# A change to a kernel

A Trainium2 kernel in raw Bass. Each change is traced through the code before it is run; then its result is given, and at the end why.

## The inputs

From the reference program:

~~~python
D_MODEL = 1024
BATCH = 1
SEQ = 1024
DEPTH = 2
DEC_BATCH = 8
DEC_SEQ = 4
PAST_LEN = 2048
PAGE_SIZE = 128
HEAD_DIM = 64
A_HEADS = 4
A_KV_HEADS = 2
IDX_HEADS = 4
IDX_DIM = 64
TOPK_MAX = 256
Q_BLOCK = 128
B_HEADS = 4
B_DK = 64
B_DV = 64
C_HEADS = 4
C_PATTERNS = ((128, 1), (512, 4), (2048, 16))
C_MAX_WINDOW = 2048
D_HEADS = 4
RET_DECAY_BASE = 5.0
ROPE_BASE = 10000.0
LIN_CHUNK = 64
N_BUCKETS = 32
MAX_DISTANCE = 2048
D_FF = -(-8 * D_MODEL // (3 * 256)) * 256
EPS = 1e-6
NEG_BIG = -1e30
F_FLOOR = 1e-30
D_IN = sum(w for _, w in IN_SPLITS)
MIX_WIDTH = (A_HEADS + C_HEADS + D_HEADS) * HEAD_DIM + B_HEADS * B_DV
kernel_name = 'hymba_style_dsa_hgrn2_dilated_retention_step'
F32 = jnp.float32
_drawn_inputs = setup_inputs
def setup_inputs(seed: int = 0) -> dict:
    key = jax.random.key(seed)
    ks = jax.random.split(key, 20)
    n_pages = PAST_LEN // PAGE_SIZE
    n_used = DEC_BATCH * n_pages
    n_pool = n_used + (n_used + 3) // 4
    c_buf = min(C_MAX_WINDOW, PAST_LEN)
    nrm = lambda k, shape, s: s * jax.random.normal(k, shape, F32)
    page_table = jax.random.permutation(ks[7], n_pool)[:n_used].reshape(DEC_BATCH, n_pages).astype(jnp.int32)
    return {
        'x_prompt': nrm(ks[0], (BATCH, SEQ, D_MODEL), 1.0),
        'x_sample': nrm(ks[1], (DEC_BATCH, DEC_SEQ, D_MODEL), 1.0),
        'cache_a_kv': nrm(ks[2], (DEPTH, n_pool, PAGE_SIZE, 2, A_KV_HEADS, HEAD_DIM), 1.0),
        'cache_a_kidx': nrm(ks[3], (DEPTH, n_pool, PAGE_SIZE, IDX_DIM), 1.0),
        'cache_c_kv': nrm(ks[4], (DEPTH, DEC_BATCH, c_buf, 2, C_HEADS, HEAD_DIM), 1.0),
        'state_hgrn': nrm(ks[5], (DEPTH, DEC_BATCH, B_HEADS, B_DK, B_DV), 1.0),
        'state_ret': nrm(ks[6], (DEPTH, DEC_BATCH, D_HEADS, HEAD_DIM, HEAD_DIM), 1.0),
        'page_table': page_table,
        'norm_mix': 1.0 + nrm(ks[8], (DEPTH, D_MODEL), 0.05),
        'w_in': nrm(ks[9], (DEPTH, D_MODEL, D_IN), D_MODEL ** -0.5),
        'hgrn_lb_logits': nrm(ks[10], (DEPTH, B_HEADS * B_DK), 1.0),
        'hgrn_norm': 1.0 + nrm(ks[11], (DEPTH, B_DV), 0.05),
        'rel_bias': nrm(ks[12], (N_BUCKETS, A_HEADS + C_HEADS), 0.1),
        'w_out': nrm(ks[13], (DEPTH, MIX_WIDTH, D_MODEL), MIX_WIDTH ** -0.5),
        'norm_ffn': 1.0 + nrm(ks[14], (DEPTH, D_MODEL), 0.05),
        'w_gate': nrm(ks[15], (DEPTH, D_MODEL, D_FF), D_MODEL ** -0.5),
        'w_up': nrm(ks[16], (DEPTH, D_MODEL, D_FF), D_MODEL ** -0.5),
        'w_down': nrm(ks[17], (DEPTH, D_FF, D_MODEL), D_FF ** -0.5),
        'norm_final': 1.0 + nrm(ks[18], (D_MODEL,), 0.05),
    }
def setup_inputs(seed=0):
    import zlib
    import numpy as np
    out = dict(_drawn_inputs(seed))
    spreads = {}
    factors = {'rel_bias': 4.374}
    for name, (base, spread) in spreads.items():
        noise = np.random.default_rng([zlib.crc32(name.encode()), seed]).standard_normal(out[name].shape)
        drawn = base * np.exp(spread * noise) if base else spread * noise
        out[name] = jnp.asarray(drawn.astype(out[name].dtype))
    for name, factor in factors.items():
        out[name] = (out[name] * factor).astype(out[name].dtype)
    return out
~~~

## The kernel

This version passes the check below. Parts that the changes do not touch are left out, as marked.

~~~python
from contextlib import ExitStack
import math
import numpy as np
import concourse.bass as bass
from concourse import mybir
F32 = mybir.dt.float32
F32R = mybir.dt.float32r
BF16 = mybir.dt.bfloat16
U32 = mybir.dt.uint32
I32 = mybir.dt.int32
ALU = mybir.AluOpType
ACT = mybir.ActivationFunctionType
AX = mybir.AxisListType.X
P = 128
# ... lines 15 to 18 left out
NS = NB * NT
TT = SEQ + NS
KR = D // P
NCH, CW = 3, TT // 3
# ... lines 23 to 35 left out
SLOT = 8 * 132
NSLOT = 4
J_A, J_B, J_CV, J_C, J_D, J_OUT, J_GU = 0, 7, 15, 17, 21, 29, 37
PART = 6
NPART, LASTR = FR // PART, FR % PART
PJ = 2 * PART + KR
NJOBS = J_GU + NPART * PJ + 2 * LASTR + KR
_c = [0]
def _take(n):
    _c[0] += n
    return _c[0] - n
C_ONES, C_BD, C_ROT = _take(P), _take(P), _take(P)
C_LM = _take(8 * P)
C_ID = C_LM
C_QD, C_KD = _take(2 * P), _take(2 * P)
C_QDS, C_KDS = _take(2 * NT), _take(2 * NT)
C_EBD = _take(2 * 16)
C_REP = _take(P)
C_TOK = _take(NS)
C_TRI = _take(P)
C_SEQM = _take(NS)
C_NM = _take(NB)
C_BITF = _take(32)
NCONST = _c[0]
DECAYS = H * (P + NS)
# ... lines 61 to 67 stand in the diff
HALF = PAST // 2
KB = [WKEY, MIX, 14848]
SP, SPT = 10560, 12672
LOG = [10560, SC]
PTB = [14656, SC + 4096]
OSB = [QZA, SC + 6144]
BIAS = [[WKEY, SS], [0, 2048]]
PAIRS = [((0, 2), (1, 3)), ((0, 1), (2, 3))]
FIRST, TIES = FLAGS + 2100, WORK - 1536
QF, KG, TB, ATT_B, ATT_D = AQ, AQ + 2 * TT, WKEY, 12672, AQ
ZB = AQ
TW = [0, 528, 264, 128, 64, 32, 16, 8]
KT = SC
ST, SIN, VB, KTS, ATS = KT + 2048, KT + 3072, KT + 4096, KT + 6144, KT + 6400
# ... lines 82 to 88 stand in the diff
HNH, HDH = 8448, 16896
HDL = HDH + PART * TT
WH = HDL + PART * TT
SIL = WH + NSLOT * 1024
HT = SIL + 3 * CW
INIT = 16896
SCO = [0, 384, 896, 1536, 2304, 3200]
def build(nc, xT, wjobs, gains, consts, bits_u, ropet, decays, onehot, linemask, relb, lblog, ptab,
          ikT, kT_pool, v_pool, ckT, cv, sh, sr,
          yT, akT, aikT, avP, avS, ckTo, cvP, cvS, hgP, hgS, rtP, rtS):
    ctx = ExitStack()
    with ctx:
        def sb(name, shape, dt=F32, stack=ctx):
            return stack.enter_context(nc.sbuf_tensor(name, shape, dt))
        with ExitStack() as once:
            Hn = sb("Hn", [P, KR, TT], F32, once)
            WS = sb("WS", [P, NSLOT, SLOT], F32, once)
            U = sb("U", [P, WORK], F32, once)
        HnR = sb("HnR", [P, KR, TT], F32R)
        WSR = sb("WSR", [P, NSLOT, SLOT], F32R)
        sb("U_0", [P, HNH])
        HNHR = sb("HNHR", [P, KR, TT], F32R)
        HDHR = sb("HDHR", [P, PART * TT], F32R)
        HDLR = sb("HDLR", [P, PART * TT], F32R)
        WHR = sb("WHR", [P, NSLOT, 1024], F32R)
# ... lines 114 to 125 left out
        PS = ctx.enter_context(nc.psum_tensor("PS", [P, 8, 512], F32))
# ... lines 127 to 132 left out
        dval = nc.dram_tensor("dval", (P, 2, 9 * P), F32, kind="Internal").ap()
# ... lines 134 to 147 left out
        vq_in = {n: ctx.enter_context(nc.semaphore(f"vq_in{n}")) for n in (0, 3, 5, 7)}
        w_in = [ctx.enter_context(nc.semaphore(f"w_in{i}")) for i in range(NSLOT)]
        layer_sems = []
        def sem(name):
            s = ctx.enter_context(nc.semaphore(name))
            layer_sems.append(s)
            return s
        nrm_sq, nrm_acc, nrm_sum, nrm_inv, nrm_done = map(
            sem, ("nrm_sq", "nrm_acc", "nrm_sum", "nrm_inv", "nrm_done"))
        pj_ps, pj_ev = sem("pj_ps"), sem("pj_ev")
        pd_ps, pd_ev, pd_in = sem("pd_ps"), sem("pd_ev"), sem("pd_in")
        pd_st = [sem(f"pd_st{i}") for i in range(3)]
        out_dma, x_out, x_in = sem("out_dma"), sem("x_out"), sem("x_in")
        sc_ps, sc_relu, sc_acc = sem("sc_ps"), sem("sc_relu"), sem("sc_acc")
        iqz0, iqz = sem("iqz0"), sem("iqz")
        ik_in = [sem(f"ik_in{i}") for i in range(NB)]
        ss_ps, ss_relu, ss_wsel, ss_sum, ss_done = map(sem, ("ss_ps", "ss_relu", "ss_wsel", "ss_sum", "ss_done"))
        bi_in = [sem("bi_in0"), sem("bi_in1")]
        at_qk, at_add, at_exp, at_rc, at_tr, at_pt, at_pv, at_rb, at_mix = map(
            sem, ("at_qk", "at_add", "at_exp", "at_rc", "at_tr", "at_pt", "at_pv", "at_rb", "at_mix"))
        qz0, qz = sem("qz0"), sem("qz")
        kp_in = [sem("kp_in0"), sem("kp_in1"), sem("kp_in2")]
# ... lines 170 to 176 stand in the diff
            sem, ("g_qf", "g_z", "g_att", "g_msk", "g_msa", "g_sat"))
        g_ready, g_tr, g_kn, g_kv, g_s, g_in, g_vb = map(
            sem, ("g_ready", "g_tr", "g_kn", "g_kv", "g_s", "g_in", "g_vb"))
        g_sin, g_skv, g_sst, g_o, g_sq, g_mean, g_cen, g_inv, g_gate, g_mix = map(
            sem, ("g_sin", "g_skv", "g_sst", "g_o", "g_sq", "g_mean", "g_cen", "g_inv", "g_gate", "g_mix"))
        gu_ps, gu_silu, gu_h = sem("gu_ps"), sem("gu_silu"), sem("gu_h")
        w_split, dn_ps, dn_add = sem("w_split"), sem("dn_ps"), sem("dn_add")
        sbias_in = sem("sbias_in")
        def cst(c, n):
            return CT[:, c:c + n]
        ident = cst(C_ID, P)
        def rows(base, n):
            return U[:, base:base + n * TT].rearrange("p (r t) -> p r t", t=TT)
        aq, iq, br, cr = rows(AQ, 3), rows(IQ, 3), rows(BR, 6), rows(CR, 4)
        na = U[:, AV:AV + 9 * 132].rearrange("p (i c) -> p i c", c=132)
        ncv = U[:, CV:CV + 9 * 256].rearrange("p (i c) -> p i c", c=256)
        nbi = U[:, BI:BI + 9 * 256].rearrange("p (i c) -> p i c", c=256)
        dr, zd = Hn[:, 0:6, :], rows(ZD, 4)
        ndv = Hn[:, 6:8, :].rearrange("p r t -> p (r t)")[:, 0:2048].rearrange("p (i c) -> p i c", c=256)
        vown = (nbi[0:NS, 8, :], U[0:NS, DOWN:DOWN + 256])
        mixall = rows(MIX, KR)
        mixa, mixb, mixc, mixd = (mixall[:, 2 * m:2 * m + 2, :] for m in range(4))
        kld, qed = Hn[:, 0:2, :], Hn[:, 2:4, :]
        scs = [U[:, SC + SCO[i - 2]:SC + SCO[i - 2] + (i + 1) * P] for i in range(2, TILES)]
        ss = U[0:NS, SS:SS + SW]
        def bc(ap, axis, n):
            dims = [list(q) for q in ap.ap]
            dims.insert(axis, [0, n])
            return bass.AP(ap.tensor, ap.offset, dims)
        def DG(u):
            return dgt[:, u % 2, :]
        MX, RS, RC = sm[:, 140:144], sm[:, 144:148], sm[:, 148:152]
        WQ = sm[:, 8:44].rearrange("p (i h) -> p i h", h=4)
        WCOL = sm[:, 44:45]
        CNT, NEED, CGT = sm[:, 45:52], sm[:, 52:59], sm[:, 59:66]
        GMIX, GFFN, HG = sm[:, 66:74], sm[:, 74:82], sm[:, 82:83]
        LB, OML, EPSC = sm[:, 83:85], sm[:, 85:87], sm[:, 90:91]
        SMX, SRS, SRC = sm[:, 87:88], sm[:, 88:89], sm[:, 89:90]
        WSEL = sm[:, 96:128]
        THR, CAND, KEEP, SGN = smu[:, 0:7], smu[:, 7:14], smu[:, 14:21], smu[:, 21:28]
        THRF, CANDF = THR.bitcast(F32), CAND.bitcast(F32)
        NRM = ((nrm_sq, nrm_acc, nrm_sum, nrm_inv, 0), (nrm_sq, nrm_acc, nrm_sum, nrm_inv, 1),
               (first_sq, first_acc, first_sum, first_inv, 0))
        NRM_AT = (0, 1, 1)
# ... lines 221 to 226 stand in the diff
        proj = []
        for r in range(3):
            proj.append((J_A + r, "T", iq[:, r, :], 128))
        proj.append((J_A + 3, "N", na, 132))
        for r in range(3):
            proj.append((J_A + 4 + r, "T", aq[:, r, :], 128))
        for r in range(6):
            proj.append((J_B + r, "T", br[:, r, :], 128))
        for r in range(2):
            proj.append((J_B + 6 + r, "N", nbi[:, :, r * P:(r + 1) * P], 128))
        for r in range(2):
            proj.append((J_CV + r, "N", ncv[:, :, r * P:(r + 1) * P], 128))
        for r in range(4):
            proj.append((J_C + r, "T", cr[:, r, :], 128))
        PI, PA, PB, PCV, PC = range(0, 4), range(4, 7), range(7, 15), range(15, 17), range(17, 21)
        PROJ_NO = {q[0]: n for n, q in enumerate(proj)}
        def ffn_place(j):
            p = min((j - J_GU) // PJ, NPART)
            return p, j - J_GU - p * PJ, PART if p < NPART else LASTR
        def job_floats(j):
            if j == J_A + 3:
                return 8 * 132
# ... lines 249 to 252 left out
        def slot_used(j):
            if j in PROJ_NO:
                return pj_ps, PROJ_NO[j] + 1
            if J_D <= j < J_OUT:
                return pd_ps, 3 * (j - J_D) + 3
            if j < J_GU:
                return wo_ps, 3 * (j - J_OUT + 1)
# ... lines 260 to 294 left out
        def pages(eng, L, pool_ap, dst, done, n, part=0):
# ... lines 296 to 304 left out
        def _(pool):
            pool.wait_ge(line_out, 16)
            pool.dma_start(btile, bass.AP(bline.tensor, 1155, [[LINE, 8], [-1, P], [1, SEQ]])).then_inc(tile_tab, 16)
            with pool.Fori(0, DEPTH) as L:
                def load(j, n):
                    if j >= NSLOT:
                        pool.wait_ge(*slot_used(j - NSLOT))
                    pool.dma_start(slot(j, n), wjobs[bass.ds(L * NJOBS + j, 1), :, 0:n].rearrange(
                        "a p n -> (a p) n")).then_inc(w_in[j % NSLOT], 16)
# ... lines 314 to 321 left out
                for j in range(NJOBS):
# ... lines 323 to 332 left out
                    elif j == J_OUT:
                        values(7)
                    load(j, job_floats(j))
                for i in range(NSLOT):
# ... lines 337 to 342 left out
        def _(sp):
# ... lines 344 to 366 left out
            with sp.Fori(0, DEPTH) as L:
# ... lines 368 to 371 left out
                def store(dst, src):
                    sp.dma_start(dst, src).then_inc(out_dma, 16)
# ... lines 374 to 395 left out
                sp.wait_ge(out_dma, 48)
# ... lines 397 to 403 left out
                    pages(sp, L, kT_pool, KB[n % 3], kp_in[n % 3], n)
                for n in (2, 1, 4, 6):
                    if n < 3:
                        sp.wait_ge(as_k, (0, 8, 6)[n])
                    else:
                        sp.wait_ge(as_v, n - 2)
                    pages(sp, L, v_pool, KB[n % 3], vp_in[n % 3], n)
                sp.wait_ge(as_v, 7)
                sp.wait_ge(tile_tab, 16)
                bias_tiles(0, 0)
                for i in range(3):
                    sp.wait_ge(pd_st[i], 16 * (STAGED.count(i) + (i > 0)))
                bias_tiles(0, 1)
                sp.dma_start(dr, dtok).then_inc(pd_in, 16)
                for r in range(2):
                    sp.dma_start(ndv[:, :, r * P:(r + 1) * P],
                                 dval[:, r, 0:8 * P].rearrange("p (i c) -> p i c", c=P)).then_inc(pd_in, 16)
                sp.wait_ge(at_mix, NU)
                sp.dma_start(U[:, SIN:SIN + 1024], lay(sh)).then_inc(st_in, 16)
                sp.wait_ge(g_sst, 1)
                store(lay(hgP), U[:, ST + 7 * P:ST + 8 * P])
                store(lay(hgS), U[:, SIN:SIN + 1024])
                sp.wait_ge(g_mix, 1)
# ... lines 427 to 438 stand in the diff
                        sp.dma_start(U[:, SIN:SIN + 1024], lay(sr)).then_inc(st_in, 16)
                    if n >= 3:
                        sp.wait_ge(as_k, NB + n - 2)
                    sp.dma_start(U[:, CB[n % 3]:CB[n % 3] + 2 * CK],
                                 ckT[bass.ds(L * NB + n, 1)].rearrange("a p n -> (a p) n")).then_inc(kp_in[n % 3], 16)
                for n in range(NB):
                    if n < 3:
                        sp.wait_ge(as_k, NB + (7, 8, 8)[n])
                    else:
                        sp.wait_ge(as_v, NB + n - 2)
                    sp.dma_start(U[:, CB[n % 3]:CB[n % 3] + 2 * CK],
                                 cv[bass.ds(L * NB + n, 1)].rearrange("a p n -> (a p) n")).then_inc(vp_in[n % 3], 16)
                sp.wait_ge(out_dma, 144)
                sp.wait_ge(as_mix, 2)
                sp.dma_start(X, xres).then_inc(x_in, 16)
                sp.wait_ge(g_sst, 2)
                store(lay(rtP), U[:, ST + 7 * P:ST + 8 * P])
                store(lay(rtS), U[:, SIN:SIN + 1024])
                sp.wait_ge(out_dma, 176)
                sp.wait_ge(layer_done, 4 * (L + 1))
                sp.sem_inc(scrap, 1)
                sp.sem_clear(range(layer_sems[0].num, layer_sems[-1].num + 1))
                sp.sem_inc(layer_go, 1)
            sp.wait_ge(nrm_done, 6)
            sp.dma_start(yT, Hn[:, :, :]).then_inc(out_dma, 16)
            sp.wait_ge(out_dma, 16)
        @block.tensor
        def _(pe):
# ... lines 467 to 472 left out
            def norm_sums(which):
                _, acc, done, _, base = NRM[which]
                o = ACC[NRM_AT[which]]
                for c in range(NCH):
                    pe.wait_ge(acc, 9 * base + 6 + c + 1)
                    mm(PS[:, (6 + c) % 8, 0:CW], cst(C_ONES, P), U[:, o + c * CW:o + (c + 1) * CW],
                       start=True, stop=True).then_inc(done, 1)
            def project(L, nos):
                for n in nos:
                    j, kind, _, nc_ = proj[n]
                    loaded(pe, L, j)
# ... lines 484 to 486 left out
                    w = slot(j, 8 * nc_).rearrange("p (k c) -> p k c", c=nc_)
                    if kind == "T":
                        for c in range(NCH):
                            for k in range(KR):
                                if n == 0 and k % 4 == 0:
                                    pe.wait_ge(nrm_done, 2 * c + k // 4 + 1)
                                i = mm(PS[:, base + c, 0:CW], w[:, k, :], Hn[:, k, c * CW:(c + 1) * CW],
# ... lines 494 to 591 left out
            def retain(L, i, chunks=range(NCH)):
                loaded(pe, L, J_D + i)
                w = slot(J_D + i, 1024).rearrange("p (k c) -> p k c", c=P)
                for c in chunks:
                    if i:
                        pe.wait_ge(pd_ev, 3 * i - 2 + c)
                    if i < 6:
                        for k in range(KR):
                            m = mm(PS[:, 5 + c, 0:CW], w[:, k, :], Hn[:, k, c * CW:(c + 1) * CW],
# ... lines 601 to 675 left out
            def sample_c():
# ... lines 677 to 697 left out
                   skip_group_check=True).then_inc(as_qk, 1)
                pe.wait_ge(as_dg, 2)
                pt = CPT
                for b in range(2):
                    for j in range(4 * b, 4 * b + 4):
                        w = P if j < 7 else NS
                        m = mm(PS[0:w, 4 + b, (j % 4) * P:(j % 4 + 1) * P],
                               U[:, CP + j * P:CP + j * P + w], DG(0), start=True, stop=True)
                    m.then_inc(as_tr, 1)
                pe.wait_ge(as_pt, 7)
                for hp in range(2):
                    mm(PS[:, 6 + hp, 0:64], ncv[0:NS, 8, hp * P:(hp + 1) * P],
                       U[0:NS, pt + 7 * P + hp * 64:pt + 7 * P + hp * 64 + 64], start=True, stop=False,
                       skip_group_check=True)
                for n in range(NB):
                    pe.wait_ge(vp_in[n % 3], 16 * NPAGE * (1, 2, 1)[n % 3] + 16 * (n // 3 + 1))
                    for hp in range(2):
                        out = PS[:, 6 + hp, 0:64].rearrange("p (h t) -> p h t", h=2)[:, :, n * NT:(n + 1) * NT]
                        for j in range(7):
                            pj = U[:, pt + j * P + hp * 64:pt + j * P + hp * 64 + 64].rearrange(
                                "p (h t) -> p h t", h=2)
                            o = CB[n % 3] + j * 256 + hp * P
# ... lines 720 to 738 stand in the diff
                kl, qe = (kg, qf) if k == 0 else (kld, qed)
                att = att_units(k)
                def o_at(h, c):
                    a, r = (h % 2) * 64, h // 2
                    return PS[a:a + 64, 2 * r + c // 4, (c % 4) * P:(c % 4 + 1) * P]
                def keys(l, a, r):
                    return zd[a:a + 64, 2 + r, :] if k == 1 else kg[a:a + 64, r, :]
                def quer(l, a, r):
                    return zd[a:a + 64, r, :] if k == 1 else (br if l == 0 else qf)[a:a + 64, r, :]
                def transposes(r):
                    for c in range(TILES):
                        m = pe.transpose(PS[:, 6 + c // 4, (c % 4) * P:(c % 4 + 1) * P], kl[:, r, c * P:(c + 1) * P],
                                         ident)
                    m.then_inc(g_tr, 1)
                def values(r):
                    for c in range(TILES):
                        for a in range(2):
                            h = a + 2 * r
                            m = mm(o_at(h, c), nbd[:, c, h * 64:(h + 1) * 64], att[:, r, a, c, :],
                                   start=c % 4 == 0, stop=False, skip_group_check=True)
                def products(r):
                    for c in range(TILES):
# ... lines 761 to 767 left out
                for s, (l, r, half) in enumerate(steps):
# ... lines 769 to 778 left out
                    for i, c in enumerate(range(4 * half, 4 * half + 4) if l == 0 else range(TILES)):
                        for a in range(2):
                            t = slice(c * P, (c + 1) * P)
# ... lines 782 to 832 left out
                m.then_inc(g_in, 1)
# ... lines 834 to 840 left out
            def head_mean(k, src, ready, done, times):
                pe.wait_ge(*ready)
                pe.wait_ge(g_sst, k + 1)
                for r in range(2):
                    for c in range(NCH):
                        m = mm(PS[:, 3 * r + c, 0:CW], cst(C_BD, P), src[:, r, c * CW:(c + 1) * CW],
                               start=True, stop=True)
                m.then_inc(done, 1)
            def rotate():
                pe.wait_ge(pd_in, 64)
                for u in range(12):
                    r, c = divmod(u, NCH)
                    if u >= 4:
                        pe.wait_ge(g_rotd, u - 3)
                    mm(PS[:, u % 4, 0:CW], cst(C_ROT, P), dr[:, r, c * CW:(c + 1) * CW],
                       start=True, stop=True).then_inc(g_rot, 1)
            def split_products(out, w, x, n, ready=None):
                for k in range(n):
                    if ready is not None and k % 4 == 0:
                        pe.wait_ge(nrm_done, ready + k // 4 + 1)
                    wh, wl = w(k)
                    xh, xl = x(k)
                    mm(out, wh, xh, start=k == 0, stop=False)
                    mm(out, wh, xl, start=False, stop=False)
                    i = mm(out, wl, xh, start=False, stop=k == n - 1)
                return i
            def halves(j):
# ... lines 868 to 873 stand in the diff
                    for c in range(NCH):
                        t = 3 * r + c
                        if r == 0:
                            pe.wait_ge(dn_add, f * (3 * KR) + (3 * KR - 3 if c == 0 else 3 * KR))
                        pe.wait_ge(gu_h, f * (3 * PART) + t + 1)
                        def x(k):
                            return HNHR[:, k, c * CW:(c + 1) * CW], HnR[:, k, c * CW:(c + 1) * CW]
                        for b, j in enumerate((jg, ju)):
                            if c == 0:
                                pe.wait_ge(w_split, f * PJ + 2 * r + b + 1)
                            i = split_products(PS[:, 2 * (t % 3) + b, 0:CW], halves(j), x, KR,
                                               2 * NCH + 2 * c if r == 0 and b == 0 else None)
                        i.then_inc(gu_ps, 1)
                pe.wait_ge(gu_h, f * (3 * PART) + 3 * n + 3)
                for m in range(KR):
                    j = J_GU + 2 * n + m
                    pe.wait_ge(w_split, f * PJ + 2 * n + m + 1)
                    if m >= 2:
                        pe.wait_ge(dn_add, f * (3 * KR) + 3 * KR + 3 * (m - 1))
                    for c in range(NCH):
                        def x(k):
                            o = k * TT + c * CW
                            return HDHR[:, o:o + CW], HDLR[:, o:o + CW]
                        split_products(PS[:, 3 * (m % 2) + c, 0:CW], halves(j), x, n).then_inc(dn_ps, 1)
            norm_sums(2)
            with pe.Fori(0, DEPTH) as L:
# ... lines 900 to 917 left out
                pe.wait_ge(g_inv, 1)
# ... lines 919 to 924 left out
                pe.wait_ge(g_mix, 1)
# ... lines 926 to 933 left out
                project_out(L)
# ... lines 935 to 943 left out
        def _(act):
# ... lines 945 to 947 left out
            def norm_squares(which, ready):
                sq, acc, _, _, base = NRM[which]
                at, tot = SQ[NRM_AT[which]], ACC[NRM_AT[which]]
                for m in range(KR):
# ... lines 952 to 959 left out
                    for c in range(NCH):
                        ready(3 * m + c + 1)
                        o = at + (m % 2) * TT + c * CW
                        act.activation(U[:, o:o + CW], X[:, m, c * CW:(c + 1) * CW], ACT.Square).then_inc(sq, 1)
            def norm_inverse(which):
                _, _, done, inv, base = NRM[which]
                o = VAR[NRM_AT[which]]
                for c in range(NCH):
                    act.wait_ge(done, NCH * base + c + 1)
                    act.activation(U[:, o + c * CW:o + (c + 1) * CW], PS[:, (6 + c) % 8, 0:CW], ACT.Ln, bias=EPSC,
                                   scale=1.0 / D)
                act.drain()
                for c in range(NCH):
                    v = U[:, o + c * CW:o + (c + 1) * CW]
# ... lines 974 to 979 left out
            def project(nos):
                for n in nos:
# ... lines 982 to 985 left out
                    if kind == "T":
                        for c in range(NCH):
                            act.activation(dst[:, c * CW:(c + 1) * CW], PS[:, base + c, 0:CW], ACT.Copy, scale=scale
                                           ).then_inc(pj_ev, 1 + (c == 2))
                    else:
                        for b in range(NCH):
# ... lines 992 to 1054 left out
            def retain(i, chunks=range(NCH)):
                at = STAGE[STAGED[i]]
                for c in chunks:
# ... lines 1058 to 1060 left out
                    if i < 6:
                        copy(U[:, at + c * CW:at + (c + 1) * CW], PS[:, 5 + c, 0:CW]).then_inc(pd_ev, 1)
# ... lines 1063 to 1067 left out
                if chunks[-1] == NCH - 1:
# ... lines 1069 to 1071 left out
                    else:
                        act.dma_start(dval[:, i - 6, 0:1024], U[:, at:at + 1024]).then_inc(pd_st[STAGED[i]], 16)
                        act.dma_start(dval[0:NS, i - 6, 1024:1152], U[0:NS, at + 1024:at + 1152]
                                      ).then_inc(pd_st[STAGED[i]], 16)
            def sample(L, k):
                src, n = (SP, SW) if k == 0 else (CP, CW_KEYS)
                if k == 0:
                    act.wait_ge(out_dma, 16 * 7)
# ... lines 1080 to 1129 left out
            def states(k):
# ... lines 1131 to 1139 left out
                act.wait_ge(g_in, k + 1)
# ... lines 1141 to 1143 left out
            def finish(k):
# ... lines 1145 to 1154 left out
                for r in range(2):
                    act.activation(z1[:, r, :].rearrange("p (c w) -> p c w", w=CW), PS[:, 3 * r:3 * r + 3, 0:CW],
                                   ACT.Ln, bias=EPSC)
                act.drain()
                act.activation(z1, z1, ACT.Exp, scale=-0.5).then_inc(g_inv, 1)
            def gates(f, n):
                for t in range(3 * n):
                    act.wait_ge(gu_ps, f * (3 * PART) + t + 1)
                    act.activation(U[:, SIL + (t % 3) * CW:SIL + (t % 3 + 1) * CW], PS[:, 2 * (t % 3), 0:CW],
                                   ACT.Silu).then_inc(gu_silu, 1)
            with act.Fori(0, DEPTH) as L:
# ... lines 1166 to 1170 left out
                project(PA)
                act.drain()
                spread_q(0)
                project(PB)
                project(PCV)
                project(PC)
                act.activation(br[:, 0:2, :], br[:, 0:2, :], ACT.Silu).then_inc(g_act, 1)
                act.activation(br[:, 2:4, :], br[:, 2:4, :], ACT.Sigmoid).then_inc(g_act, 1)
                sample(L, 0)
                act.wait_ge(pd_st[1], 64)
                attend(0)
                act.drain()
                evict_b()
                states(0)
                finish(0)
                act.wait_ge(g_mix, 1)
                attend(1)
                spread_q(1)
                sample(L, 1)
                act.wait_ge(out_dma, 144)
                act.drain()
                act.wait_ge(g_ready, 2)
# ... lines 1193 to 1201 stand in the diff
                act.wait_ge(gu_ps, 3 * PART * NPART + 3 * LASTR)
                norm_squares(1, lambda n: act.wait_ge(dn_add, 3 * KR * (NPART + 1) + n))
                norm_inverse(1)
                act.drain().then_inc(layer_done, 1)
                act.wait_ge(layer_go, L + 1)
                act.sem_inc(scrap, 1)
        @block.vector
        def _(v):
            tt, ts, stt = v.tensor_tensor, v.tensor_scalar, v.scalar_tensor_tensor
            def gather(which, m):
                sq, acc, _, _, base = NRM[which]
                at, tot = SQ[NRM_AT[which]], ACC[NRM_AT[which]]
                if m < KR - 1:
                    v.wait_ge(sq, 10 * base + m + 1)
                    o = at + (m % 2) * TT
                    tt(out=U[:, tot:tot + TT], in0=U[:, tot:tot + TT], in1=U[:, o:o + TT], op=ALU.add).then_inc(acc, 1)
                    return
                v.drain()
                for c in range(NCH):
                    v.wait_ge(sq, 10 * base + m + c + 1)
                    o = at + (m % 2) * TT + c * CW
                    t = U[:, tot + c * CW:tot + (c + 1) * CW]
                    tt(out=t, in0=t, in1=U[:, o:o + CW], op=ALU.add).then_inc(acc, 1)
# ... lines 1225 to 1250 left out
            def halve(hi, lo, x):
                v.tensor_copy(hi, x)
                v.drain()
                return tt(out=lo, in0=x, in1=hi.bitcast(F32), op=ALU.subtract)
            def norm_apply(at, gain, split, ready=None):
                for c in range(NCH):
                    if ready:
                        v.wait_ge(*ready(c))
                    r = U[:, VAR[at] + c * CW:VAR[at] + (c + 1) * CW]
                    for half in range(2):
                        for q in range(4 * half, 4 * half + 4):
                            i = stt(out=Hn[:, q, c * CW:(c + 1) * CW], in0=X[:, q, c * CW:(c + 1) * CW],
                                    scalar=gain[:, q:q + 1], in1=r, op0=ALU.mult, op1=ALU.mult)
                        if split:
                            v.drain()
                            k, t = slice(4 * half, 4 * half + 4), slice(c * CW, (c + 1) * CW)
                            i = halve(HNHR[:, k, t], HnR[:, k, t], Hn[:, k, t])
# ... lines 1268 to 1363 left out
            def attend(k):
                if k == 1:
                    v.wait_ge(out_dma, 144)
# ... lines 1367 to 1394 left out
                                v.wait_ge(at_pv, ((G - 4) // NG) * NU + GROUPS[(G - 4) % NG][0] + 1)
                            o = PTB[k] + (G % 4) * 512
                            v.tensor_copy(U[:, o:o + w], PS[:, 4 + G % 2, 0:w]).then_inc(at_pt, 1)
                    if s >= 2:
                        u = s - 2
                        p, i = UNITS[u]
                        v.wait_ge(at_rb, k * NU + u + 1)
                        o = OSB[k] + (u % 2) * P
                        tt(out=(mixa, mixc)[k][:, p, i * P:(i + 1) * P], in0=PS[:, 6, 0:P], in1=U[:, o:o + P],
                           op=ALU.mult).then_inc(at_mix, 1)
            def sample(k):
                if k == 0:
                    n = SW
                else:
                    v.wait_ge(at_mix, 2 * NU)
                    v.memset(U[:, QZC:QZC + 2304], 0.0).then_inc(qz0, 1)
                    n = CW_KEYS
                v.wait_ge(as_qk, 2 * k + 1)
                v.tensor_reduce(SMX, PSF[:, 0:n], AX, ALU.max)
                v.drain()
                ts(SMX, SMX, -E ** -0.5, None, ALU.mult).then_inc(as_max, 1)
                v.wait_ge(as_exp, k + 1)
# ... lines 1417 to 1425 stand in the diff
                        xx = X[:, m, c * CW:(c + 1) * CW]
                        tt(out=xx, in0=PS[:, u % 6, 0:CW], in1=xx, op=ALU.add).then_inc(wo_add, 1)
                    if m >= 2:
                        v.drain()
                        gather(0, m - 1)
                    if m == KR - 2:
                        v.wait_ge(out_dma, 176)
                        split_weights(L, 0, 0, 1024)
                gather(0, KR - 1)
                split_weights(L, 0, 1, 1024)
            def states(k):
                if k == 0:
                    ebp = [[blk[7][:, r, c:c + 1] for c in range(TILES)] for r in range(2)]
                    ebs = [blk[2][:, r, 256:264] for r in range(2)]
                else:
                    eb = cst(C_EBD, 32).rearrange("p (r c) -> p r c", r=2)
                    ebp = [[eb[:, r, c:c + 1] for c in range(TILES)] for r in range(2)]
                    ebs = [eb[:, r, 8:16] for r in range(2)]
                for h in range(H):
                    i = tt(out=U[0:NS, VB + h * 512:VB + (h + 1) * 512].rearrange("p (n e) -> p n e", n=NB),
                           in0=bc(vown[k][:, h * 64:(h + 1) * 64], 1, NB),
                           in1=bc(CT[0:NS, C_NM:C_NM + NB], 2, 64), op=ALU.mult)
# ... lines 1448 to 1535 left out
            def finish_b():
# ... lines 1537 to 1540 left out
                v.wait_ge(g_inv, 1)
# ... lines 1542 to 1544 left out
                tt(out=mixb, in0=mixb, in1=br[:, 4:6, :], op=ALU.mult).then_inc(g_mix, 1)
            def gla_d():
# ... lines 1547 to 1551 left out
                for u in range(12):
                    r, c = divmod(u, NCH)
                    v.wait_ge(g_rot, u + 1)
                    stt(out=z[:, r, c * CW:(c + 1) * CW], in0=PS[:, u % 4, 0:CW], scalar=1.0 if r < 2 else E ** -0.5,
                        in1=sin[:, c * CW:(c + 1) * CW], op0=ALU.mult, op1=ALU.mult).then_inc(g_rotd, 1)
                for r in range(4):
                    stt(out=dr[:, r, :], in0=dr[:, r, :], scalar=1.0 if r < 2 else E ** -0.5, in1=cos,
                        op0=ALU.mult, op1=ALU.mult)
                v.drain()
                for r in range(4):
                    tt(out=z[:, r, :], in0=z[:, r, :], in1=dr[:, r, :], op=ALU.add)
                v.drain()
                for dst, zr, c0, c1 in ((qe, 0, C_QD, C_QDS), (kl, 2, C_KD, C_KDS)):
                    for r in range(2):
                        for lo, w, n, c in ((0, P, TILES, c0), (SEQ, NT, NB, c1)):
                            i = tt(out=dst[:, r, lo:lo + n * w].rearrange("p (c w) -> p c w", w=w),
                                   in0=z[:, zr + r, lo:lo + n * w].rearrange("p (c w) -> p c w", w=w),
                                   in1=bc(CT[:, c + r * w:c + (r + 1) * w], 1, n), op=ALU.mult)
                i.then_inc(g_ready, 1)
                att = att_units(1)
                dec = U[:, DEC:DEC + H * P].rearrange("p (r a t) -> p r a t", r=2, a=2)
                for s, (_, r, half) in enumerate(STEPS_D):
                    v.wait_ge(g_att, len(STEPS_B) + s + 1)
                    tt(out=att[:, r, :, 4 * half:4 * half + 4, :],
                       in0=PSF[:, 1024 * (s % 3):1024 * (s % 3 + 1)].rearrange("p (a c t) -> p a c t", a=2, c=4),
                       in1=bc(dec[:, r], 2, 4), op=ALU.mult).then_inc(g_msk, 1)
                for a in range(2):
                    i = tt(out=ats[:, a::2, :], in0=PS[0:NS, 6 + a, 0:2 * NS].rearrange("p (r t) -> p r t", r=2),
# ... lines 1580 to 1597 stand in the diff
                halve(WHR[:, j % NSLOT, 0:n], WSR[:, j % NSLOT, 0:n], slot(j, n)
                      ).then_inc(w_split, 1)
            def ffn_part(L, f, n):
                for r in range(n):
                    if r >= 1:
                        for i in (2 * r + 2, 2 * r + 3):
                            split_weights(L, f, i, 1024 if i < 2 * n else n * P)
                    for c in range(NCH):
                        t = 3 * r + c
                        v.wait_ge(gu_silu, f * (3 * PART) + t + 1)
                        hi = HDHR[:, t * CW:(t + 1) * CW]
                        lo = HDLR[:, t * CW:(t + 1) * CW]
                        x = U[:, HT + (t % 3) * CW:HT + (t % 3 + 1) * CW]
                        tt(out=x, in0=PS[:, 2 * (t % 3) + 1, 0:CW], in1=U[:, SIL + (t % 3) * CW:SIL + (t % 3 + 1) * CW],
                           op=ALU.mult)
                        v.drain()
                        halve(hi, lo, x).then_inc(gu_h, 1)
                for i in (2, 3):
                    split_weights(L, f, 2 * n + i, n * P)
                for m in range(KR):
                    for c in range(NCH):
                        v.wait_ge(dn_ps, f * (3 * KR) + 3 * m + c + 1)
                        xx = X[:, m, c * CW:(c + 1) * CW]
                        tt(out=xx, in0=PS[:, 3 * (m % 2) + c, 0:CW], in1=xx, op=ALU.add).then_inc(dn_add, 1)
# ... lines 1622 to 1625 left out
                        split_weights(L, f, 2 * n + m + 4, n * P)
                    elif n == PART:
                        split_weights(L, f, PJ + m - 4, 1024)
                if n == LASTR:
                    gather(1, KR - 1)
            v.wait_ge(line_out, 16)
            v.wait_ge(first_inv, 3)
            with v.Fori(0, DEPTH) as L:
                v.tensor_copy(GMIX, GN[:, bass.ds(L * KR, KR)])
                v.drain()
                norm_apply(1, GMIX, False)
                v.tensor_copy(GFFN, GN[:, bass.ds(L * KR + DEPTH * KR, KR)])
                v.tensor_copy(HG, GN[:, bass.ds(L + (2 * DEPTH + 1) * KR, 1)])
                v.tensor_copy(LB, LBS[:, bass.ds(L, 1), :].rearrange("p a r -> p (a r)"))
                v.drain()
                ts(OML, LB, -1.0, 1.0, ALU.mult, ALU.add)
                score()
                select()
                decay_b()
                attend(0)
                gla_b()
                states(0)
                finish_b()
# ... lines 1649 to 1656 stand in the diff
                norm_apply(0, GFFN, True, lambda c: (nrm_inv, c + 1))
                for i in (2, 3):
                    split_weights(L, 0, i, 1024)
                with v.Fori(0, NPART) as f:
                    ffn_part(L, f, PART)
                ffn_part(L, NPART, LASTR)
                v.drain().then_inc(layer_done, 1)
                v.wait_ge(layer_go, L + 1)
                v.sem_inc(scrap, 1)
            norm_apply(1, GFIN, False)
def _bucket(dist):
    max_exact = 16
    d = np.maximum(dist, 0)
    df = np.maximum(d, 1).astype(np.float32)
    large = max_exact + (np.log(df / np.float32(max_exact)) / np.float32(math.log(2048 / max_exact))
                         * np.float32(16)).astype(np.int32)
    return np.where(d < max_exact, d, np.minimum(large, 31))
def _constants():
    f = np.float32
    ct = np.zeros((P, NCONST), f)
    p = np.arange(P)
    ct[:, C_ONES:C_ONES + P] = 1
# ... lines 1679 to 1748 left out
def _layout(inp):
# ... lines 1750 to 1758 left out
    W[:, J_OUT:J_OUT + KR, :, 0:1024] = w_out.reshape(DEPTH, KR, P, 1024)
# ... lines 1760 to 1815 left out
    sp = lambda a: a.reshape(DEPTH, 2, E, 2, E).transpose(0, 3, 1, 2, 4).reshape(DEPTH, 1, H, E, E)
# ... lines 1817 to 1821 left out
~~~

## The check

Each version is built for the chip and then run in the instruction-level simulator with its race detector on. The run must end, and the outputs must be finite and agree with the reference within bounds. A version can fail by a data race, a semaphore race, a deadlock, NaN or inf, wrong values, a read of memory that it has not written, or a refusal by the build. The simulator fills memory that was never written with NaN and refuses most reads of bytes that still belong to an earlier tile.

## Change 1, to the kernel above

~~~diff
--- before.py
+++ after.py
@@ -61,7 +61,7 @@
 LINE = 2180
 XO, MIX, AQ, AV, BI, CR, CV, SC, SS, QZA, WORK = (
     0, 8448, 16896, 20064, 21252, 23556, 27780, 30084, 35332, 34308, 37412)
-SQ, ACC, VAR = (16896, 8448), (19008, 10560), (20064, 11616)
+SQ, ACC, VAR = (33664, 8448), (35776, 10560), (33664, 11616)
 BR, WKEY, IQ, RELU, IQZ, IOWN, FLAGS = 0, 6336, 8448, 11616, 13664, 14176, 11616
 IKB = [CR, CR + 2048, CR + 4096, BR]
 NIK = len(IKB)
@@ -82,7 +82,7 @@
 DILB, CP, CPT, QZC = 7168, 0, 1024, 2304
 CB = [AQ, AQ + 2 * CK, BI]
 COS, SIN_T, DEC = CV, 25472, SC + 6528
-ZD, DOWN = 21248, 20992
+ZD, DOWN = 20992, 29504
 STAGE = [10496, 34308, 34308 + 9 * P]
 STAGED = [0, 0, 1, 2, 1, 2, 1, 2]
 MIXD = MIX + 6 * TT
@@ -170,7 +170,7 @@
         vp_in = [sem("vp_in0"), sem("vp_in1"), sem("vp_in2")]
         as_k, as_qk, as_max, as_exp, as_dg, as_tr, as_pt, as_v, as_mix = map(
             sem, ("as_k", "as_qk", "as_max", "as_exp", "as_dg", "as_tr", "as_pt", "as_v", "as_mix"))
-        wo_ps, wo_add = sem("wo_ps"), sem("wo_add")
+        wo_ps, wo_add, wo_split, mx_split = map(sem, ("wo_ps", "wo_add", "wo_split", "mx_split"))
         tab_in, st_in = sem("tab_in"), sem("st_in")
         g_act, g_rot, g_rotd = sem("g_act"), sem("g_rot"), sem("g_rotd")
         g_qf, g_z, g_att, g_msk, g_msa, g_sat = map(
@@ -221,6 +221,11 @@
         GFIN = GN[:, 2 * KR * DEPTH:2 * KR * DEPTH + KR]
         def slot(j, n):
             return WS[:, j % NSLOT, 0:n]
+        def out_hi(m):
+            s = m % NSLOT
+            return HDHR[:, 4 * TT + s * 1024:4 * TT + (s + 1) * 1024] if s < 2 else HDLR[:, (s - 2) * 1024:(s - 1) * 1024]
+        def mix_hi(k):
+            return HDLR[:, 2048 + k * TT:2048 + (k + 1) * TT] if k < 4 else HDHR[:, (k - 4) * TT:(k - 3) * TT]
         SLOT_SUM = [16 * ((NJOBS - 1 - i) // NSLOT + 1) for i in range(NSLOT)]
         def loaded(eng, L, j, more=0):
             eng.wait_ge(w_in[j % NSLOT], L * SLOT_SUM[j % NSLOT] + 16 * (j // NSLOT + 1) + more * 16)
@@ -427,12 +432,12 @@
                 sp.dma_start(U[64:80, DILB:DILB + CW_KEYS], bdil.rearrange("h t s -> (h t) s")).then_inc(sbias_in, 16)
                 bias_tiles(1, 0)
                 bias_tiles(1, 1)
-                sp.dma_start(U[0:NS, DOWN:DOWN + 256].rearrange("p (r c) -> p r c", r=2), dval[0:NS, :, 8 * P:9 * P]
-                             ).then_inc(pd_in, 16)
                 for n in range(NB):
                     if n == 3:
                         sp.wait_ge(at_mix, 2 * NU)
                         sp.wait_ge(qz, 2)
+                        sp.dma_start(U[0:NS, DOWN:DOWN + 256].rearrange("p (r c) -> p r c", r=2), dval[0:NS, :, 8 * P:9 * P]
+                                     ).then_inc(pd_in, 16)
                         sp.dma_start(U[:, COS:COS + TT], ropet[:, 0:TT]).then_inc(tab_in, 16)
                         sp.dma_start(U[:, SIN_T:SIN_T + TT], ropet[:, TT:2 * TT]).then_inc(tab_in, 16)
                         sp.dma_start(U[:, DEC:DEC + DECAYS], decays).then_inc(tab_in, 16)
@@ -720,19 +725,6 @@
                             m = mm(out, U[:, o:o + P], pj[:, :, n * NT:(n + 1) * NT], start=False,
                                    stop=j == 6, skip_group_check=True)
                     m.then_inc(as_v, 1)
-            def project_out(L):
-                pe.wait_ge(g_mix, 2)
-                for m in range(KR):
-                    loaded(pe, L, J_OUT + m)
-                    w = slot(J_OUT + m, 1024).rearrange("p (k c) -> p k c", c=P)
-                    for c in range(NCH):
-                        u = 3 * m + c
-                        if u >= 6:
-                            pe.wait_ge(wo_add, u - 5)
-                        for k in range(KR):
-                            i = mm(PS[:, u % 6, 0:CW], w[:, k, :], mixall[:, k, c * CW:(c + 1) * CW],
-                                   start=k == 0, stop=k == KR - 1)
-                        i.then_inc(wo_ps, 1)
             def gla(k, steps):
                 base = len(STEPS_B) * k
                 nbd = (nbi, ndv)[k]
@@ -868,6 +860,23 @@
                 hi = WHR[:, j % NSLOT, :]
                 lo = WSR[:, j % NSLOT, 0:1024]
                 return lambda k: (hi[:, k * P:(k + 1) * P], lo[:, k * P:(k + 1) * P])
+            def project_out(L):
+                for m in range(KR):
+                    pe.wait_ge(wo_split, m + 1)
+                    hi, lo = out_hi(m), WSR[:, (J_OUT + m) % NSLOT, 0:1024]
+                    for c in range(NCH):
+                        u = 3 * m + c
+                        if u >= 6:
+                            pe.wait_ge(wo_add, u - 5)
+                        t = slice(c * CW, (c + 1) * CW)
+                        for k in range(KR):
+                            if u == 0:
+                                pe.wait_ge(mx_split, k + 1)
+                            w = slice(k * P, (k + 1) * P)
+                            mm(PS[:, u % 6, 0:CW], hi[:, w], mix_hi(k)[:, t], start=k == 0, stop=False)
+                            mm(PS[:, u % 6, 0:CW], hi[:, w], HNHR[:, k, t], start=False, stop=False)
+                            i = mm(PS[:, u % 6, 0:CW], lo[:, w], mix_hi(k)[:, t], start=False, stop=k == KR - 1)
+                        i.then_inc(wo_ps, 1)
             def ffn_part(f, n):
                 for r in range(n):
                     jg, ju = J_GU + 2 * r, J_GU + 2 * r + 1
@@ -1193,9 +1202,9 @@
                 states(1)
                 finish(1)
                 act.wait_ge(g_mix, 2)
+                act.wait_ge(out_dma, 176)
                 norm_squares(0, lambda n: act.wait_ge(wo_add, n))
                 norm_inverse(0)
-                act.wait_ge(out_dma, 176)
                 with act.Fori(0, NPART) as f:
                     gates(f, PART)
                 gates(NPART, LASTR)
@@ -1417,9 +1426,19 @@
                 v.reciprocal(SRC, SRS)
                 v.drain()
                 ts(DG(0), ident, SRC, None, ALU.mult).then_inc(as_dg, 1)
+            def split_out(L, m):
+                j = J_OUT + m
+                loaded(v, L, j)
+                if m >= NSLOT:
+                    v.wait_ge(wo_ps, 3 * (m - NSLOT + 1))
+                halve(out_hi(m), WSR[:, j % NSLOT, 0:1024], slot(j, 1024)).then_inc(wo_split, 1)
+            def split_mix(k):
+                halve(mix_hi(k), HNHR[:, k, :], mixall[:, k, :]).then_inc(mx_split, 1)
             def add_out(L):
                 v.wait_ge(x_in, 16)
                 for m in range(KR):
+                    if 2 <= m < 6:
+                        split_out(L, m + 2)
                     for c in range(NCH):
                         u = 3 * m + c
                         v.wait_ge(wo_ps, u + 1)
@@ -1580,18 +1599,26 @@
                            in1=U[0:NS, DEC + H * P:DEC + DECAYS].rearrange("p (h t) -> p h t", h=H)[:, a::2, :],
                            op=ALU.mult)
                 i.then_inc(g_sat, 1)
-            def finish_d():
+            def finish_d(L):
                 z1 = Hn[:, 2:4, :]
+                v.wait_ge(g_in, 2)
+                for k in range(4, 6):
+                    split_mix(k)
                 v.wait_ge(g_mean, 2)
                 for r in range(2):
                     m3 = mixd[:, r, :].rearrange("p (c w) -> p c w", w=CW)
                     i = stt(out=m3, in0=PS[:, 3 * r:3 * r + 3, 0:CW], scalar=-1.0, in1=m3, op0=ALU.mult, op1=ALU.add)
                 i.then_inc(g_cen, 1)
+                for m in range(4):
+                    split_out(L, m)
                 v.wait_ge(g_inv, 2)
                 tt(out=mixd, in0=mixd, in1=z1, op=ALU.mult)
                 v.drain()
                 v.wait_ge(g_gate, 2)
                 tt(out=mixd, in0=mixd, in1=dr[:, 4:6, :], op=ALU.mult).then_inc(g_mix, 1)
+                v.drain()
+                for k in range(6, 8):
+                    split_mix(k)
             def split_weights(L, f, i, n):
                 j = J_GU + i
                 loaded(v, L, j, f * (PJ // NSLOT))
@@ -1649,8 +1676,10 @@
                 attend(1)
                 sample(1)
                 gla_d()
+                for k in range(4):
+                    split_mix(k)
                 states(1)
-                finish_d()
+                finish_d(L)
                 add_out(L)
                 v.drain().then_inc(gu_h, 3)
                 v.drain().then_inc(dn_add, 3 * KR)
~~~

### Trace

1. Hunks in order:
 - SQ/ACC/VAR[0] move to U[33664], U[35776], U[33664].
 - ZD moves to 20992 and DOWN to 29504.
 - Semaphores wo_split and mx_split are added.
 - `out_hi` and `mix_hi` are views of HDHR/HDLR.
 - The DOWN DMA moves to n == 3.
 - The old `project_out` is removed, with its `g_mix` 2 and w_in waits.
 - The new `project_out` makes three split products per k into banks u%6.
 - ACT's out_dma 176 wait moves ahead of `norm_squares(0)`.
 - `split_out` and `split_mix` are added, with calls in `add_out` and `finish_d` and after `gla_d`.

2. Addresses, with TT = 1056. HNHR is U[8448:16896], exactly `mixall`. HDHR is 16896..23232, HDLR 23232..29568, WHR 29568..33664, SIL 33664..34720, HT 34720..35776. `out_hi` slots 0 and 1 are 21120..23168; slots 2 and 3 are 23232..25280. `mix_hi(0..3)` is 25280..29504 and `mix_hi(4..7)` is 16896..21120. None of these overlap each other, and every index stays inside its tensor.

3. Does the in-place split destroy its source? `v.tensor_copy(hi, x)`, drain, then `tt(out=lo, in0=x, ...)` with lo on x's own bytes and the same elements. WSR slot against WS slot is the same case. The subtraction is elementwise on identical addresses, so nothing is lost. The operands are SBUF F32/F32R, as in the existing `split_weights`.

4. ZD and DOWN. ZD is 20992..25216. `att_units(1)` at AQ takes 4096 floats and ends at 20992, so the two abut. SIN_T starts at 25472. DOWN is 29504..29760: inside ncv tiles 6 and 7, clear of tile 8 at 29828, after COS (ends 28836) and below KT at 30084. Its DMA now follows `sp.wait_ge(at_mix, 2 * NU)`, so `attend(1)` has finished with ncv. DVE passed out_dma 144 before `attend(1)`, so the older stores have landed. pd_in still totals 16+32+16 = 64 for `rotate`. `rotate` needs g_rotd from `gla_d`, which follows `sample(1)`, so the later DMA makes no cycle.

5. `split_mix(0..3)` follows `gla_d` and overwrites SIN_T and COS. Their readers are the earlier stt calls on DVE, with drains between, and ZD ends at 25216, below 25280. Are mixa and mixb final? mixb ends with DVE's own g_mix 1; the sample writers are partly in unprinted lines. No printed later reader wants the unsplit rows.

6. `split_mix(4,5)` writes 16896..19008 over att. `v.wait_ge(g_in, 2)` precedes it, and PE's final inter-chunk matmul carries that increment. The Trainium skill's TensorE page has matmuls complete in program order, so att and zd reads are over. The same wait covers `out_hi(0..3)` over zd and `mix_hi(6,7)`. The drain after the gating multiply precedes `split_mix(6)`.

7. Weight slots. Jobs 29..32 occupy slots 1,2,3,0, and `out_hi` uses m%4. `split_out(4)` at add_out m=2 waits for job 33, which Pool loads after wo_ps 3; DVE has already consumed wo_ps 6. At m=5, `split_out(7)` needs wo_ps 12. PE's u=11 needs only wo_add 6 and wo_split 4, both met. PE at m=7 needs wo_split 8 and, for u=21, wo_add 16, which DVE reaches. At m=6 job 37 needs wo_ps 15. No cycle appears.

8. New SQ/ACC/VAR. SQ[0] covers part of SIN (33156..34180) and VB. The SIN store is finished by out_dma 176, now awaited before `norm_squares(0)`; SP reaches 176 without needing add_out. ACC 35776..36832 covers KTS, ATS and the start of DEC, whose readers precede g_mix 2. VAR chunk c lies exactly on SIL chunk c. ACT writes SIL chunk c only after gu_ps c+1, which follows both nrm_done halves of that chunk. That closes.

9. The removed block's waits: w_in is carried through DVE to wo_split. `pe.wait_ge(g_mix, 2)` did more than guarantee mixd. What now guards PSUM banks 0..5? The users before `project_out` are the second `head_mean` of k=1, writing `PS[:, 3 * r + c, 0:CW]`, and ACT's reader in `finish(1)`: `act.activation(z1..., PS[:, 3 * r:3 * r + 3, 0:CW], ACT.Ln, bias=EPSC)`. ACT signals the end with g_inv 2. DVE waits for it and then posts g_mix 2, so the old PE wait covered the Ln reads.

10. New first trip, m=0, u=0, k=0: PE needs `wo_split` 1 and `mx_split` 1. mx_split 1 comes from `split_mix(0)`, well before `states(1)`. wo_split 1 comes from `split_out(L, 0)`, placed after g_cen and before `v.wait_ge(g_inv, 2)`. Six mx_split counts exist before g_inv 2: k=0..3, then 4 and 5. PE may therefore issue products k=0..5 into bank 0 while ACT's Ln for r=0 reads banks 0..2. Only k=6 waits for mx_split 7, which lies behind g_inv 2.

11. Could another wait order them? PE's preceding `head_mean` waits g_sst 2 and its `ready` pair, all before the Ln. The calls between `pe.wait_ge(g_mix, 1)` and `project_out(L)` are left out. The only printed PE wait on g_inv is the one for 1, and the diff adds none for 2. u<6 skips wo_add. Hence the start matmul in bank 0 is unordered with ACT's read. The likely timing overlaps too: DVE can finish its first split while squares and variance sums run, so PE enters immediately after the sums, just as ACT starts Ln. The Trainium skill's PSUM page calls TensorE writing and ScalarE reading one bank × quadrant a collision, not arbitrated.

12. Banks 1..5 are safe: u=1 comes after k=7 of u=0, hence after mx_split 8 and g_inv 2. Only bank 0 is exposed.

13. Weighing: addresses, slots and counts close. The forecast is a data race on PSUM bank 0 between the first output-projection matmuls and the Ln read, with corrupted variance as a later symptom. The remaining doubt is a g_inv 2 wait in the unprinted PE lines.

Verdict before the run: it fails with a data race (chance of passing: 23 in 100).

### Result

The version failed with a data race.

~~~text
PsumBankConflict: PSUM bank conflict (core 0): Activation READ(PS) and the earlier PE WRITE(PS) both use PSUM bank 0, partitions 0-31, and nothing orders them: the earlier instruction is PE instruction #2887 and engine Activation is only synchronized with PE instructions through #2880.
Prior Instruction I-10870 :  PE Matmult wait:S[mx_split]>=3 out=[dt.float32@PS_set:[[4096, 128], [1, 352]]] in=[dt.float32r@HDLR_set+4160:[[6336, 128], [1, 352]], dt.float32r@HDHR_set+4480:[[6336, 128], [1, 128]]] start_tensor_calc=False stop_tensor_calc=False tile_size=(128, 128) tile_position=(0, 0) 
Current Instruction I-14469 : ACT Activation wait:S[g_mean]>=3 out=[dt.float32@Hn_set+2112:[[8448, 128], [1, 1056]]] in=[dt.float32@PS_set:[[4096, 128], [512, 3], [1, 352]], dt.float32@sm_set+90:[[160, 128], [1, 1]], 1, 0] func=ActivationFunctionType.Ln 
~~~

## Trying a fix

Steps 10 and 11 found this fault. `wait:S[mx_split]>=3` is the k=2 product: `HDLR_set+4160` is 2048 + 2*1056. ACT's Ln, waiting on `g_mean` 3, knows PE only through #2880, not #2887. PE needs `g_inv` 2, which ACT posts after the Ln reads.

~~~diff
--- before.py
+++ after.py
@@ -862,4 +862,5 @@
                 return lambda k: (hi[:, k * P:(k + 1) * P], lo[:, k * P:(k + 1) * P])
             def project_out(L):
+                pe.wait_ge(g_inv, 2)
                 for m in range(KR):
                     pe.wait_ge(wo_split, m + 1)
~~~

ACT drains between the Ln reads and the Exp that posts `g_inv` 2, so every write of `project_out` now follows the reads of banks 0 to 2. The head sums precede the wait on PE, and ACT needs nothing from `project_out` to post the count, so no cycle forms. The count is 2 in each layer. The remaining risk is a hidden fault in the moved buffers or in left-out writers of mixc. Chance of passing: 84 in 100.

The patched version passed the check.

The run confirms that `pe.wait_ge(g_inv, 2)` removes the conflict and that no other fault shows in the check; the patched version was not run on a chip. The patch cures the fault. It gives up the overlap of the k=0..5 products with ACT's Ln and Exp, while the split products and DVE's early splits stay. The moved addresses and the earlier `out_dma` wait passed only together, so none is proven alone.

## Why change 1 failed

The rule is from the message and the Trainium skill's PSUM page: a TensorE write and a ScalarE read of one bank and quadrant must be ordered. The page says that the chip raises an error and that colliding reads mostly return wrong data. Harm is possible whenever the two overlap (not run). Before the change `pe.wait_ge(g_mix, 2)` protected the read, since DVE posts that count only after ACT's `g_inv` 2.

The trace in hindsight. Steps 9 to 12 hold and decided the case. The result settles step 13's doubt: no `g_inv` 2 wait in unprinted PE lines orders the pair. Step 5 rested partly on left-out sample writers, and step 11 partly on left-out calls and a guess at timing. The patched version shows no other failure in the check, which leaves the address moves and slot counts of steps 2 to 8 unchallenged there.

To carry over. When one coarse wait is replaced by per-piece semaphores so that matmuls may start earlier, list every ScalarE or VectorE access to PSUM, read or write, that the old wait also covered, and check that the first matmul into the same bank and quadrant is still ordered after the last of them.
